# A change to a kernel

A Trainium2 kernel in Tile for eight cores. Each change is traced through the code before it is run; then its result is given, and at the end why.

## The inputs

From the reference program:

~~~python
D_MODEL = 1024
BATCH = 1
SEQ = 256
DEPTH = 2
POOL_WINDOWS = (2, 4, 8, 16)
N_POOL_GROUPS = 4
POOL_GROUP_DIM = 64
POOL_WIDTH = N_POOL_GROUPS * POOL_GROUP_DIM
DIFF_HEADS = 6
DIFF_HEAD_DIM = 64
DIFF_V_DIM = 2 * DIFF_HEAD_DIM
DIFF_QK = 2 * DIFF_HEADS * DIFF_HEAD_DIM
DIFF_WIDTH = DIFF_HEADS * DIFF_V_DIM
DIFF_QBLOCK = 128
CONV_CH = 256
CONV_WIDTH = 31
MOBA_HEADS = 6
MOBA_HEAD_DIM = 128
MOBA_WIDTH = MOBA_HEADS * MOBA_HEAD_DIM
MOBA_BLOCK = 256
MOBA_TOPK = 3
MOBA_QCHUNK = 16
MIX_WIDTH = POOL_WIDTH + DIFF_WIDTH
AB_IN = POOL_WIDTH + 2 * DIFF_QK + DIFF_WIDTH
CD_IN = 2 * CONV_CH + 3 * MOBA_WIDTH
D_FF = -(-8 * D_MODEL // (3 * 256)) * 256
N_AB = (DEPTH + 1) // 2
N_CD = DEPTH // 2
EPS = 1e-6
NEG = -1e30
kernel_name = "hybrid_pool_diffattn_conformer_moba_trunk"
_drawn_inputs = setup_float32
def setup_float32(seed: int = 0) -> dict:
    key = jax.random.key(0)
    ks = jax.random.split(key, 20)
    f32 = jnp.float32
    def nrm(k, shape, s):
        return jax.random.normal(k, shape, f32) * s
    return {
        "x": nrm(ks[0], (BATCH, SEQ, D_MODEL), 1.0),
        "norm_mix_g": 1.0 + nrm(ks[1], (DEPTH, D_MODEL), 0.02),
        "norm_ffn_g": 1.0 + nrm(ks[2], (DEPTH, D_MODEL), 0.02),
        "norm_final_g": 1.0 + nrm(ks[3], (D_MODEL,), 0.02),
        "ab_w_in": nrm(ks[4], (N_AB, D_MODEL, AB_IN), D_MODEL ** -0.5),
        "ab_w_out": nrm(ks[5], (N_AB, MIX_WIDTH, D_MODEL), MIX_WIDTH ** -0.5),
        "pool_w": nrm(ks[6], (N_AB, N_POOL_GROUPS, POOL_GROUP_DIM, POOL_GROUP_DIM), POOL_GROUP_DIM ** -0.5),
        "pool_scale": 1.0 + nrm(ks[7], (N_AB, POOL_WIDTH), 0.02),
        "diff_lambda": nrm(ks[8], (N_AB, 4, DIFF_HEAD_DIM), 0.1),
        "diff_subln_g": 1.0 + nrm(ks[9], (N_AB, DIFF_V_DIM), 0.02),
        "cd_w_in": nrm(ks[10], (N_CD, D_MODEL, CD_IN), D_MODEL ** -0.5),
        "cd_w_out": nrm(ks[11], (N_CD, MIX_WIDTH, D_MODEL), MIX_WIDTH ** -0.5),
        "conv_w": nrm(ks[12], (N_CD, CONV_WIDTH, CONV_CH), CONV_WIDTH ** -0.5),
        "conv_b": nrm(ks[13], (N_CD, CONV_CH), 0.02),
        "conv_ln_g": 1.0 + nrm(ks[14], (N_CD, CONV_CH), 0.02),
        "conv_ln_b": nrm(ks[15], (N_CD, CONV_CH), 0.02),
        "ffn_w_gate": nrm(ks[16], (DEPTH, D_MODEL, D_FF), D_MODEL ** -0.5),
        "ffn_w_up": nrm(ks[17], (DEPTH, D_MODEL, D_FF), D_MODEL ** -0.5),
        "ffn_w_down": nrm(ks[18], (DEPTH, D_FF, D_MODEL), D_FF ** -0.5),
    }
def setup_float32(seed=0):
    import zlib
    import numpy as np
    out = dict(_drawn_inputs(seed))
    spreads = {}
    factors = {'norm_ffn_g': 3.253,
     'norm_final_g': 3.013,
     'pool_scale': 7.182,
     'diff_subln_g': 3.933,
     'conv_b': 5.781,
     'conv_ln_g': 8.0,
     'conv_ln_b': 8.0}
    for name, (base, spread) in spreads.items():
        noise = np.random.default_rng([zlib.crc32(name.encode()), seed]).standard_normal(out[name].shape)
        drawn = base * np.exp(spread * noise) if base else spread * noise
        out[name] = __import__('jax').numpy.asarray(drawn.astype(out[name].dtype))
    for name, factor in factors.items():
        out[name] = (out[name] * factor).astype(out[name].dtype)
    return out
def setup_inputs():
    return {k: jnp.asarray(v).astype(jnp.bfloat16) for k, v in setup_float32(0).items()}
~~~

## The kernel

This version passes the check below.

~~~python
import numpy as np
import ml_dtypes
import concourse.bass as bass
from concourse import mybir
AF = mybir.ActivationFunctionType
ALU = mybir.AluOpType
AX = mybir.AxisListType
BF = mybir.dt.bfloat16
F32 = mybir.dt.float32
ALL = ("core_a", "core_b", "hbm")
EPS = 1e-6
WINDOWS = (2, 4, 8, 16)
def input_shard_spec():
    return {
        "ab_w_out": (None, None, ALL),
        "cd_w_out": (None, None, ALL),
        "ffn_w_gate": (None, None, ALL),
        "ffn_w_up": (None, None, ALL),
        "ffn_w_down": (None, ALL, None),
    }
def _bf(a):
    return np.ascontiguousarray(a.astype(ml_dtypes.bfloat16))
def _consts():
    i = np.arange(128)
    ident = np.eye(128, dtype=np.float32)
    mask = np.where(i[None, :] <= i[:, None], 0.0, -1e30).astype(np.float32)
    c1 = _bf(np.concatenate([ident, mask], axis=1))
    bands = []
    s, t = i[:, None], i[None, :]
    for w in WINDOWS:
        inside = ((t - s) >= 0) & ((t - s) < w)
        first = np.where(inside, 1.0 / np.minimum(t + 1, w), 0.0) - ident
        own = np.where(inside, 1.0 / w, 0.0) - ident
        prev = np.where((t + 128 - s) < w, 1.0 / w, 0.0)
        bands += [first, own, prev]
    cband = _bf(np.concatenate(bands, axis=1))
    wide = np.zeros((128, 15 * 128), np.float32)
    wide[:, 7 * 128:8 * 128] = ident
    sel = np.zeros((128, 8, 128), np.float32)
    for p in range(128):
        for c in range(8):
            sel[p, c, (p % 16) * 8 + c] = 1.0
    same = (i[:, None] // 8 == i[None, :] // 8).astype(np.float32)
    spread = (np.arange(8)[:, None] == (i[None, :] % 8)).astype(np.float32)
    return dict(c1=c1, cband=cband, wide=_bf(wide), sel=_bf(sel.reshape(128, 1024)),
                same=np.ascontiguousarray(same), spread=_bf(spread))
def kernel(tc, ins, outs):
    nc = tc.nc
    groups = [list(range(8))]
    pid = nc.partition_id()
    cst = {k: nc.inline_tensor(v, name="cst_" + k) for k, v in _consts().items()}
    x = ins["x"][0]
    out = outs[0][0]
    from contextlib import ExitStack
    with ExitStack() as es:
        pool = es.enter_context(tc.sbuf_pool(name="sbuf", bufs=1))
        wk = es.enter_context(tc.sbuf_pool(name="work", bufs=2))
        pa = es.enter_context(tc.psum_pool(name="pacc", bufs=4))
        pt = es.enter_context(tc.psum_pool(name="ptr", bufs=2))
        ps = es.enter_context(tc.psum_pool(name="pst", bufs=2))
        names = ["y0", "h0", "r0", "n0", "y1", "h1"]
        land = {(n, X): pool.tile([128, 8, 128], BF, name=f"l_{n}_{X}") for n in names for X in (0, 1)}
        for X in (0, 1):
            land["r1", X] = pool.tile([128, 1024], BF, name=f"l_r1_{X}")
            land["o", X] = pool.tile([128, 8, 128], BF, name=f"l_o_{X}")
        xt = [pool.tile([128, 1024], BF, name=f"x{X}") for X in (0, 1)]
        for X in (0, 1):
            nc.sync.dma_start(out=xt[X][:], in_=x[X * 128:(X + 1) * 128, :])
        for n in ("h0", "n0", "h1"):
            for X in (0, 1):
                land[n + "s", X] = pool.tile([128, 8, 1], F32, name=f"l_{n}s_{X}")
        keys = list(land)
        with tc.collective(replica_groups=groups, shared_outs=[land[k][:] for k in keys], sems=len(keys)) as cc:
            sem = dict(zip(keys, cc.sems))
            def prog(role):
                _role(nc, tc, cc, sem, land, pool, wk, pa, pt, ps, ins, cst, xt, x, out, pid, role)
            with tc.If(pid == 0) as c0:
                prog(0)
            with c0.Else():
                with tc.If(pid == 1) as c1:
                    prog(1)
                with c1.Else():
                    prog(2)
def _role(nc, tc, cc, sem, land, pool, wk, pa, pt, ps, ins, cst, xt, x, out, pid, role):
    attn = role == 2
    mm = nc.tensor.matmul
    act = nc.scalar.activation
    V = nc.vector
    nc.scalar.preload_act_table_set("exp_and_others")
    def sb(shape, dtype, name):
        return pool.tile(shape, dtype, name=f"{name}")
    def tmp(shape, dtype, tag):
        return wk.tile(shape, dtype, name=tag)
    def acc(n=512):
        return pa.tile([128, n], F32, name="acc")
    def tr(n=1024):
        return pt.tile([128, n], BF, name="tr")
    def small(n=512):
        return ps.tile([128, n], F32, name="st")
    c1 = sb([128, 256], BF, "c1")
    nc.scalar.dma_start(out=c1[:], in_=cst["c1"][:, :])
    ident, mask = c1[:, 0:128], c1[:, 128:256]
    nv = 12 if attn else 82
    vr = sb([128, 128], BF, "vr")
    def own(src):
        return src[:, bass.ds(pid * 128, 128)] if attn else src[:, role * 128:(role + 1) * 128]
    nc.scalar.dma_start(out=vr[0:8, :], in_=ins["norm_mix_g"][0].rearrange("(k p) -> k p", p=128))
    nc.scalar.dma_start(out=vr[8:9, :], in_=own(ins["norm_ffn_g"][0:1, :]))
    nc.scalar.dma_start(out=vr[9:10, :], in_=own(ins["norm_mix_g"][1:2, :]))
    nc.scalar.dma_start(out=vr[10:11, :], in_=own(ins["norm_ffn_g"][1:2, :]))
    nc.scalar.dma_start(out=vr[11:12, :], in_=ins["diff_subln_g"][:, :])
    if not attn:
        for r0, n in ((12, "pool_scale"), (14, "conv_b"), (16, "conv_ln_g"), (18, "conv_ln_b")):
            nc.scalar.dma_start(out=vr[r0:r0 + 2, :], in_=ins[n][:, :].rearrange("a (k p) -> (a k) p", p=128))
        nc.scalar.dma_start(out=vr[20:82, :], in_=ins["conv_w"][0].rearrange("a (k p) -> (a k) p", p=128))
    def wload(eng, name, src, k=8):
        f = src.shape[1]
        t = sb([128, k, f], BF, name)
        for k0 in range(0, k, 4):
            eng.dma_start(out=t[:, k0:k0 + 4, :], in_=src[k0 * 128:(k0 + 4) * 128, :].rearrange("(k p) f -> p k f", p=128))
        return t
    w0, w1 = ins["ab_w_in"][0], ins["cd_w_in"][0]
    def load_qkv(name, w, base):
        t = sb([128, 8, 384], BF, name)
        v = w[:, base:base + 2304].rearrange("(k p) (j c) -> p k j c", p=128, j=3)
        for k in range(0, 8, 2):
            for j in range(3):
                nc.sync.dma_start(out=t[:, k:k + 2, j * 128:(j + 1) * 128],
                                  in_=w[k * 128:(k + 2) * 128, bass.ds(pid * 128 + (base + j * 768 - 256), 128)].rearrange("(k p) f -> p k f", p=128))
        return t
    if attn:
        win0 = load_qkv("win0", w0, 256)
    else:
        win0 = wload(nc.sync, "win0", w0[:, role * 128:(role + 1) * 128])
    xc = sb([128, 2, 128], BF, "xc")
    xcol = x[:, bass.ds(pid * 128, 128)] if attn else x[:, role * 128:(role + 1) * 128]
    nc.sync.dma_start(out=xc[:], in_=xcol.rearrange("(k p) f -> p k f", p=128))
    if attn:
        lam_r = sb([128, 256], BF, "lam_r")
        nc.scalar.dma_start(out=lam_r[:], in_=ins["diff_lambda"][:, :, :].rearrange("a b c -> a (b c)").partition_broadcast(128)
                            if False else ins["diff_lambda"][0].flatten().partition_broadcast(128))
    else:
        bands = sb([128, 2, 3, 128], BF, "bands")
        nc.scalar.dma_start(out=bands[:], in_=cst["cband"][:, role * 768:(role + 1) * 768].rearrange("p (g k t) -> p g k t", g=2, k=3))
        pw = sb([128, 128], BF, "pw")
        nc.gpsimd.memset(pw[:], 0.0)
        for g in (0, 1):
            nc.scalar.dma_start(out=pw[g * 64:(g + 1) * 64, g * 64:(g + 1) * 64], in_=ins["pool_w"][0, 2 * role + g])
    wo0 = wload(nc.sync, "wo0", ins["ab_w_out"][0])
    wg, wu, wd = [None, None], [None, None], [None, None]
    def load_ffn(l):
        wg[l] = wload(nc.sync, f"wg{l}", ins["ffn_w_gate"][l])
        wu[l] = wload(nc.sync, f"wu{l}", ins["ffn_w_up"][l])
        d = ins["ffn_w_down"][l]
        t = sb([128, 3, 1024], BF, f"wd{l}")
        for k0 in (0, 1):
            nc.sync.dma_start(out=t[:, k0, :], in_=d[k0 * 128:(k0 + 1) * 128, :])
        nc.sync.dma_start(out=t[0:96, 2, :], in_=d[256:352, :])
        wd[l] = t
    load_ffn(0)
    if attn:
        win1 = load_qkv("win1", w1, 512)
    else:
        win1 = wload(nc.sync, "win1", w1[:, 0:512])
    wo1 = wload(nc.sync, "wo1", ins["cd_w_out"][0])
    load_ffn(1)
    er = sb([128, 1024], BF, "er")
    wide = cst["wide"]
    nc.sync.dma_start(out=er[:], in_=wide[:, bass.ds(896 - pid * 128, 1024)] if attn else wide[:, 896 - role * 128:1920 - role * 128])
    sel = sb([128, 8, 128], BF, "sel")
    nc.sync.dma_start(out=sel[:], in_=cst["sel"][:, :].rearrange("p (c m) -> p c m", c=8))
    same = sb([128, 128], F32, "same")
    nc.sync.dma_start(out=same[:], in_=cst["same"][:, :])
    spread = sb([8, 128], BF, "spread")
    nc.sync.dma_start(out=spread[:], in_=cst["spread"][:, :])
    g8 = sb([8, 128], BF, "g8")
    nc.sync.dma_start(out=g8[:], in_=ins["norm_final_g"][:].rearrange("(c f) -> c f", f=128))
    ones = sb([128, 128], BF, "ones")
    V.memset(ones[:], 1.0)
    vp = tr()
    nc.tensor.transpose(vp[:, 0:nv], vr[0:nv, :], ident[0:nv, 0:nv])
    vec = sb([128, 84], F32, "vec")
    V.tensor_copy(vec[:, 0:nv], vp[:, 0:nv])
    if attn:
        gsub = sb([128, 1], F32, "gsub")
        V.tensor_scalar(gsub[:], vec[:, 11:12], 0.8, None, op0=ALU.mult)
        lp = sb([128, 2, 64], F32, "lp")
        lr = lam_r[:].rearrange("p (a b c) -> p a b c", a=2, b=2)
        V.tensor_tensor(lp[:], lr[:, :, 0, :], lr[:, :, 1, :], op=ALU.mult)
        ls = sb([128, 2], F32, "ls")
        V.tensor_reduce(ls[:], lp[:], axis=AX.X, op=ALU.add)
        le = sb([128, 2], F32, "le")
        act(le[:], ls[:], AF.Exp)
        nlam = sb([128, 1], F32, "nlam")
        V.scalar_tensor_tensor(nlam[:], le[:, 1:2], -0.2, le[:, 0:1], op0=ALU.add, op1=ALU.subtract)
    h = [sb([128, 128], F32, f"h{X}") for X in (0, 1)]
    xcp = tr()
    for X in (0, 1):
        nc.tensor.transpose(xcp[:, X * 128:(X + 1) * 128], xc[:, X, :], ident)
    for X in (0, 1):
        V.tensor_copy(h[X][:], xcp[:, X * 128:(X + 1) * 128])
    def send(key, src, **pat):
        inc = cc.remote_dma_broadcast_einops(land[key][:], src, remote_sem=sem[key], **pat)
        cc.wait_inc(sem[key], inc, acquire=[land[key][:]])
    def gather(n, X, src):
        send((n, X), src, repeat="R p f -> S p R f")
    mhalf = sb([128, 1], F32, "mhalf")
    V.memset(mhalf[:], -0.5)
    def rsqrt(ss, scale, tag):
        m = tmp([128, 1], F32, tag + "m")
        V.tensor_scalar(m[:], ss, scale, EPS, op0=ALU.mult, op1=ALU.add)
        r = tmp([128, 1], F32, tag + "r")
        nc.gpsimd.tensor_tensor(r[:], m[:], mhalf[:], op=ALU.pow)
        return r
    hgp = {}
    def prescale(X, col):
        t = sb([128, 128], F32, f"hgp{col}{X}")
        V.tensor_scalar(t[:], h[X][:], vec[:, col:col + 1], None, op0=ALU.mult)
        hgp[X] = t
    def publish(n, X, p, col):
        hn = sb([128, 128], F32, f"h_{n}{X}")
        V.tensor_tensor(hn[:], p, h[X][:], op=ALU.add)
        hg = sb([128, 128], BF, f"hg_{n}{X}")
        V.scalar_tensor_tensor(hg[:], p, vec[:, col:col + 1], hgp[X][:], op0=ALU.mult, op1=ALU.add)
        gather(n, X, hg[:])
        sq = tmp([128, 128], BF, "sq")
        act(sq[:], hn[:], AF.Square)
        ss = small()
        mm(ss[:, 0:1], sq[:], ones[:, 0:1], start=True, stop=True)
        st = sb([128, 1], F32, f"st_{n}{X}")
        V.tensor_copy(st[:], ss[:, 0:1])
        gather(n + "s", X, st[:])
        h[X] = hn
    def token_rstd(n, X):
        ss = tmp([128, 1], F32, "tss")
        V.tensor_reduce(ss[:], land[n + "s", X][:].rearrange("p r b -> p (r b)"), axis=AX.X, op=ALU.add)
        return rsqrt(ss[:], 1.0 / 1024, "t")
    kT, vS = [None, None], [None, None]
    qz = [None, None]
    if attn:
        for X in (0, 1):
            qz[X] = sb([128, 2, 128], BF, f"qz{X}")
            V.memset(qz[X][:], 0.0)
    def qkv(X, src, win, rstd, qscale, l):
        p = acc()
        for k in range(8):
            mm(p[:, 0:384], src[:, k, :], win[:, k, :], start=(k == 0), stop=(k == 7))
        q = tmp([128, 256], BF, "qk")
        V.tensor_scalar(q[:], p[:, 0:256], rstd[:], None, op0=ALU.mult)
        v = sb([128, 128], BF, f"v{l}{X}")
        act(v[:], p[:, 256:384], AF.Copy, scale=rstd[:])
        t = tr()
        for j in (0, 1):
            nc.tensor.transpose(t[:, j * 128:(j + 1) * 128], q[:, j * 128:(j + 1) * 128], ident)
        qT = sb([128, 128], BF, f"qT{l}{X}")
        k_ = sb([128, 128], BF, f"kT{l}{X}")
        V.tensor_copy(k_[:], t[:, 128:256])
        kT[X], vS[X] = k_, v
        if l == 1:
            act(qT[:], t[:, 0:128], AF.Copy, scale=qscale)
            return [qT[:]]
        for u in (0, 1):
            rows = slice(u * 64, (u + 1) * 64)
            act(qz[X][rows, u, :], t[rows, 0:128], AF.Copy, scale=qscale)
        return [qz[X][:, u, :] for u in (0, 1)]
    def softmax(X, qT, subs):
        nk = 128 * (X + 1)
        s = acc()
        sv = s[:, 0:subs * nk].rearrange("p (s k) -> p s k", s=subs)
        for u in range(subs):
            for kt in range(X + 1):
                o = sv[:, u, kt * 128:(kt + 1) * 128]
                mm(o, qT[u], kT[kt][:], start=True, stop=(kt != X))
                if kt == X:
                    mm(o, ident, mask, start=False, stop=True)
        nm = tmp([128, subs], F32, f"nm{subs}")
        V.tensor_reduce(nm[:], sv, axis=AX.X, op=ALU.max, negate=True)
        P = tmp([128, subs, nk], BF, f"P{subs}{X}")
        sm = tmp([128, subs], F32, f"sm{subs}")
        for u in range(subs):
            act(P[:, u, :], sv[:, u, :], AF.Exp, bias=nm[:, u:u + 1], accum_out=sm[:, u:u + 1])
        ri = tmp([128, subs], F32, f"ri{subs}")
        V.reciprocal(ri[:], sm[:])
        return P, ri
    def transposed(a, n, tag):
        t = tr()
        for j in range(n):
            nc.tensor.transpose(t[:, j * 128:(j + 1) * 128], a[:, j * 128:(j + 1) * 128], ident)
        o = tmp([128, n, 128], BF, tag)
        V.tensor_copy(o[:].rearrange("p a b -> p (a b)"), t[:, 0:n * 128])
        return o
    xT = [None, None]
    def l0_pre(X):
        sq = tmp([128, 1024], BF, "xsq")
        ss = tmp([128, 1], F32, "xss")
        act(sq[:], xt[X][:], AF.Square, accum_out=ss[:])
        r = rsqrt(ss[:], 1.0 / 1024, "x")
        t = tr()
        for k in range(8):
            nc.tensor.transpose(t[:, k * 128:(k + 1) * 128], xt[X][:, k * 128:(k + 1) * 128], ident)
        xT[X] = sb([128, 8, 128], BF, f"xT{X}")
        V.tensor_tensor(xT[X][:], t[:].rearrange("p (k t) -> p k t", k=8),
                        vec[:, 0:8].unsqueeze(2).to_broadcast([128, 8, 128]), op=ALU.mult)
        return r
    def l0_attn(X):
        r = l0_pre(X)
        qT = qkv(X, xT[X], win0, r, 0.125, 0)
        P, ri = softmax(X, qT, 2)
        nk = 128 * (X + 1)
        r1 = tmp([128, 1], F32, "r1n")
        V.tensor_tensor(r1[:], ri[:, 1:2], nlam[:], op=ALU.mult)
        t1 = tmp([128, nk], BF, f"t1{X}")
        V.tensor_scalar(t1[:], P[:, 1, :], r1[:], None, op0=ALU.mult)
        a = tmp([128, nk], BF, f"a{X}")
        V.scalar_tensor_tensor(a[:], P[:, 0, :], ri[:, 0:1], t1[:], op0=ALU.mult, op1=ALU.add)
        aT = transposed(a, X + 1, f"aT{X}")
        o = small()
        for kt in range(X + 1):
            mm(o[:, 0:128], aT[:, kt, :], vS[kt][:], start=(kt == 0), stop=(kt == X))
        sq = tmp([128, 128], BF, "osq")
        ss = tmp([128, 1], F32, "oss")
        act(sq[:], o[:, 0:128], AF.Square, accum_out=ss[:])
        rr = rsqrt(ss[:], 1.0 / 128, "o")
        y = tmp([128, 128], BF, "y")
        V.tensor_scalar(y[:], o[:, 0:128], rr[:], None, op0=ALU.mult)
        t = tr()
        nc.tensor.transpose(t[:, 0:128], y[:], ident)
        yT = sb([128, 128], BF, f"yT0{X}")
        V.tensor_scalar(yT[:], t[:, 0:128], gsub[:], None, op0=ALU.mult)
        gather("y0", X, yT[:])
    uS = [None, None]
    def l0_pool(X):
        r = l0_pre(X)
        p = acc()
        for k in range(8):
            mm(p[:, 0:128], xT[X][:, k, :], win0[:, k, :], start=(k == 0), stop=(k == 7))
        u = sb([128, 128], BF, f"u{X}")
        V.tensor_scalar(u[:], p[:, 0:128], r[:], None, op0=ALU.mult)
        uS[X] = u
        dT = small()
        for g in (0, 1):
            cols = slice(g * 64, (g + 1) * 64)
            if X == 0:
                mm(dT[cols, 0:128], uS[0][:, cols], bands[:, g, 0, :], start=True, stop=True)
            else:
                mm(dT[cols, 0:128], uS[0][:, cols], bands[:, g, 2, :], start=True, stop=False)
                mm(dT[cols, 0:128], uS[1][:, cols], bands[:, g, 1, :], start=False, stop=True)
        d = tmp([128, 128], BF, "dT")
        V.tensor_copy(d[:], dT[:, 0:128])
        yp = small()
        mm(yp[:, 0:128], pw[:], d[:], start=True, stop=True)
        yT = sb([128, 128], BF, f"yT0{X}")
        sc = vec[:, 12 + role:13 + role]
        V.tensor_scalar(yT[:], yp[:, 0:128], sc, None, op0=ALU.mult)
        gather("y0", X, yT[:])
    hb = {}
    def out_proj(X, l):
        Y = land[f"y{l}", X]
        p = small()
        w = wo0 if l == 0 else wo1
        for k in range(8):
            if l == 1 and k < 2:
                rhs = Y[:, 0:2, k * 64:(k + 1) * 64]
                o = p[:, 0:128].rearrange("p (a b) -> p a b", a=2)
            else:
                rhs, o = Y[:, k, :], p[:, 0:128]
            mm(o, w[:, k, :], rhs, start=(k == 0), stop=(k == 7))
        publish(f"h{l}", X, p[:, 0:128], 8 if l == 0 else 10)
        if l == 0:
            prescale(X, 9)
        else:
            hb[X] = sb([128, 128], BF, f"hb{X}")
            act(hb[X][:], h[X][:], AF.Copy)
    def ffn(X, l):
        H = land[f"h{l}", X]
        r = token_rstd(f"h{l}", X)
        rh = tmp([128, 1], F32, "rh")
        V.tensor_scalar(rh[:], r[:], 0.5, None, op0=ALU.mult)
        r2 = tmp([128, 1], F32, "r2")
        V.tensor_tensor(r2[:], r[:], rh[:], op=ALU.mult)
        g, u = acc(), acc()
        for k in range(8):
            mm(g[:, 0:352], H[:, k, :], wg[l][:, k, :], start=(k == 0), stop=(k == 7))
        for k in range(8):
            mm(u[:, 0:352], H[:, k, :], wu[l][:, k, :], start=(k == 0), stop=(k == 7))
        a = tmp([128, 352], BF, "fa")
        th = tmp([128, 352], BF, "fth")
        act(th[:], g[:, 0:352], AF.Tanh, scale=rh[:])
        gs = tmp([128, 352], BF, "fgs")
        V.tensor_scalar(gs[:], g[:, 0:352], r2[:], None, op0=ALU.mult)
        w = tmp([128, 352], BF, "fw")
        V.scalar_tensor_tensor(w[:], th[:], 1.0, gs[:], op0=ALU.add, op1=ALU.mult)
        V.tensor_tensor(a[:], u[:, 0:352], w[:], op=ALU.mult)
        t = tr()
        for j in (0, 1):
            nc.tensor.transpose(t[:, j * 128:(j + 1) * 128], a[:, j * 128:(j + 1) * 128], ident)
        nc.tensor.transpose(t[0:96, 256:384], a[:, 256:352], ident)
        aT = tmp([128, 3, 128], BF, "faT")
        V.tensor_copy(aT[:, 0:2, :].rearrange("p a b -> p (a b)"), t[:, 0:256])
        V.tensor_copy(aT[0:96, 2, :], t[0:96, 256:384])
        kk = [128, 128, 96]
        part = sb([128, 8, 128], BF, f"part{l}{X}")
        if l == 0:
            for half in (0, 1):
                p = acc()
                for dt in range(4):
                    c = (half * 4 + dt) * 128
                    for j in range(3):
                        mm(p[:, dt * 128:(dt + 1) * 128], wd[l][0:kk[j], j, c:c + 128], aT[0:kk[j], j, :],
                           start=(j == 0), stop=(j == 2))
                dst = part[:, half * 4:half * 4 + 4, :].rearrange("p a b -> p (a b)")
                if half == 0:
                    act(dst, p[:], AF.Copy)
                else:
                    V.tensor_copy(dst, p[:])
            send(("r0", X), part[:], rearrange="R p S f -> S p R f")
        else:
            pf = part[:].rearrange("p a b -> p (a b)")
            for half in (0, 1):
                p = acc()
                c = slice(half * 512, half * 512 + 512)
                mm(p[:], hb[X][:], er[:, c], start=True, stop=False)
                for j in range(3):
                    mm(p[:], aT[0:kk[j], j, :], wd[l][0:kk[j], j, c], start=False, stop=(j == 2))
                if half == 0:
                    act(pf[:, c], p[:], AF.Copy)
                else:
                    V.tensor_copy(pf[:, c], p[:])
            send(("r1", X), pf, rearrange="R (S t) f -> S (R t) f")
    def reduce0(X):
        R = land["r0", X]
        p = small()
        for k in range(8):
            mm(p[:, 0:128], ident, R[:, k, :], start=(k == 0), stop=(k == 7))
        publish("n0", X, p[:, 0:128], 9)
        prescale(X, 10)
    def l1_attn(X):
        H = land["n0", X]
        r = token_rstd("n0", X)
        qT = qkv(X, H, win1, r, 128 ** -0.5, 1)
        P, ri = softmax(X, qT, 1)
        nk = 128 * (X + 1)
        a = tmp([128, nk], BF, f"a{X}")
        V.tensor_scalar(a[:], P[:, 0, :], ri[:], None, op0=ALU.mult)
        aT = transposed(a, X + 1, f"aT{X}")
        o = small()
        for kt in range(X + 1):
            mm(o[:, 0:128], vS[kt][:], aT[:, kt, :], start=(kt == 0), stop=(kt == X))
        yT = sb([128, 128], BF, f"yT1{X}")
        V.tensor_copy(yT[:], o[:, 0:128])
        gather("y1", X, yT[:])
    def l1_conv(X):
        t0 = X * 128 + role * 64
        lo = max(t0 - 30, 0)
        n, pad = t0 + 64 - lo, 30 - (t0 - lo)
        segs = []
        pos = lo
        while pos < t0 + 64:
            hx = pos // 128
            end = min((hx + 1) * 128, t0 + 64)
            segs.append((hx, pos - hx * 128, end - pos, pos - lo))
            pos = end
        pr = [acc(), acc()]
        for hx, s, m, o in segs:
            H = land["n0", hx]
            for c in (2, 3, 0, 1):
                for k in range(8):
                    mm(pr[c // 2][:, (c % 2) * 94 + o:(c % 2) * 94 + o + m], win1[:, k, c * 128:(c + 1) * 128],
                       H[:, k, s:s + m], start=(k == 0), stop=(k == 7))
        r = token_rstd("n0", X)
        dr = tmp([128, 128], F32, "cdr")
        V.tensor_scalar(dr[:], ident, r[:], None, op0=ALU.mult)
        rp = small()
        mm(rp[:, 0:128], onesf[:], dr[:], start=True, stop=True)
        act(Rall[:, X * 128:(X + 1) * 128], rp[:, 0:128], AF.Copy)
        Rb = Rall[:, lo:lo + n].unsqueeze(1).to_broadcast([128, 2, n])
        uv = pr[0][:, 0:188].rearrange("p (c t) -> p c t", c=2)[:, :, 0:n]
        bv = pr[1][:, 0:188].rearrange("p (c t) -> p c t", c=2)[:, :, 0:n]
        br = tmp([128, 2, 94], F32, "cbr")
        V.tensor_tensor(br[:, :, 0:n], bv, Rb, op=ALU.mult)
        e = tmp([128, 2, 94], F32, "ce")
        act(e[:, :, 0:n], br[:, :, 0:n], AF.Tanh, scale=0.5)
        ur = tmp([128, 2, 94], F32, "cur")
        V.tensor_tensor(ur[:, :, 0:n], uv, Rb, op=ALU.mult)
        hg = tmp([128, 2, 94], BF, "chg")
        if pad:
            V.memset(hg[:, :, 0:pad], 0.0)
        for c in (0, 1):
            V.scalar_tensor_tensor(hg[:, c, pad:94], e[:, c, 0:n], 1.0, ur[:, c, 0:n], op0=ALU.add, op1=ALU.mult)
        cp = acc()
        for c in (0, 1):
            for j in range(31):
                mm(cp[:, c * 64:(c + 1) * 64], diag[:, j, c, :], hg[:, c, j:j + 64], start=(j == 0), stop=(j == 30))
        cb = tmp([128, 2, 64], BF, "cb")
        act(cb[:, 0, :], cp[:, 0:64], AF.Identity, bias=vec[:, 14:15])
        V.tensor_scalar(cb[:, 1, :], cp[:, 64:128], vec[:, 15:16], None, op0=ALU.add)
        dp = acc()
        for c in (0, 1):
            for c2 in (c, 1 - c):
                mm(dp[:, c * 64:(c + 1) * 64], centre[:, 0 if c2 == c else 1, :], cb[:, c2, :], start=(c2 == c), stop=(c2 != c))
        dq = tmp([128, 2, 64], BF, "cdq")
        act(dq[:].rearrange("p a b -> p (a b)"), dp[:, 0:128], AF.Square)
        va = small()
        for c in (0, 1):
            mm(va[0:64, 0:1], dq[:, c, :], ones[:, 0:1], start=(c == 0), stop=(c == 1))
        vm = tmp([64, 1], F32, "cvm")
        V.tensor_scalar(vm[:], va[0:64, 0:1], 1.0 / 256, EPS, op0=ALU.mult, op1=ALU.add)
        rs = tmp([64, 1], F32, "crs")
        nc.gpsimd.tensor_tensor(rs[:], vm[:], mhalf[0:64, :], op=ALU.pow)
        ds = tmp([64, 64], F32, "cds")
        V.tensor_scalar(ds[:], ident[0:64, 0:64], rs[:], None, op0=ALU.mult)
        rb = small()
        mm(rb[:, 0:64], onesf[0:64, :], ds[:], start=True, stop=True)
        rbs = tmp([128, 64], F32, "crbs")
        act(rbs[:], rb[:, 0:64], AF.Copy)
        z = tmp([128, 2, 64], F32, "cz")
        V.tensor_tensor(z[:], dp[:, 0:128].rearrange("p (c t) -> p c t", c=2), rbs[:].unsqueeze(1).to_broadcast([128, 2, 64]), op=ALU.mult)
        zh = tmp([128, 2, 64], F32, "czh")
        for c in (0, 1):
            V.tensor_scalar(zh[:, c, :], z[:, c, :], lnh[:, c:c + 1], lnh[:, 2 + c:3 + c], op0=ALU.mult, op1=ALU.add)
        tz = tmp([128, 2, 64], F32, "ctz")
        act(tz[:], zh[:], AF.Tanh)
        yT = sb([128, 128], BF, f"yT1{X}")
        fl = lambda t: t[:].rearrange("p a b -> p (a b)")
        V.scalar_tensor_tensor(yT[:], fl(tz), 1.0, fl(zh), op0=ALU.add, op1=ALU.mult)
        gather("y1", X, yT[:])
    def final(X):
        R = land["r1", X]
        p = small()
        for c in range(8):
            mm(p[:, 0:128], sel[:, c, :], R[:, c * 128:(c + 1) * 128], start=(c == 0), stop=(c == 7))
        sq = tmp([128, 128], F32, "zsq")
        ss = tmp([128, 1], F32, "zss")
        act(sq[:], p[:, 0:128], AF.Square, accum_out=ss[:])
        tot = small()
        mm(tot[:, 0:1], same[:], ss[:], start=True, stop=True)
        r = rsqrt(tot[:, 0:1], 1.0 / 1024, "z")
        o = sb([128, 128], BF, f"o{X}")
        V.scalar_tensor_tensor(o[:], p[:, 0:128], r[:], gf[:], op0=ALU.mult, op1=ALU.mult)
        gather("o", X, o[:])
        if role == 0:
            dst = out[X * 128:(X + 1) * 128, :].rearrange("(R t) (c f) -> (t c) R f", R=8, f=128) if False else \
                out[X * 128:(X + 1) * 128, :].flatten().rearrange("(R p f) -> p R f", R=8, p=128)
            nc.sync.dma_start(out=dst, in_=land["o", X][:])
    mixer0 = l0_attn if attn else l0_pool
    mixer1 = l1_attn if attn else l1_conv
    mixer0(0)
    mixer0(1)
    prescale(0, 8)
    prescale(1, 8)
    out_proj(0, 0)
    out_proj(1, 0)
    if not attn:
        diag = sb([128, 31, 2, 128], BF, "diag")
        wh = sb([128, 62], F32, "wh")
        V.tensor_scalar(wh[:], vec[:, 20:82], 0.5, None, op0=ALU.mult)
        for j in range(31):
            for c in (0, 1):
                V.tensor_scalar(diag[:, j, c, :], ident, wh[:, 2 * j + c:2 * j + c + 1], None, op0=ALU.mult)
        centre = sb([128, 2, 128], BF, "centre")
        V.memset(centre[:, 1, :], -1.0 / 256)
        V.tensor_scalar(centre[:, 0, :], ident, -1.0 / 256, None, op0=ALU.add)
        onesf = sb([128, 128], F32, "onesf")
        V.memset(onesf[:], 1.0)
        Rall = sb([128, 256], F32, "Rall")
        lnh = sb([128, 4], F32, "lnh")
        V.tensor_scalar(lnh[:], vec[:, 16:20], 0.5, None, op0=ALU.mult)
    ffn(0, 0)
    ffn(1, 0)
    gp = small()
    mm(gp[:, 0:128], spread[:], g8[:], start=True, stop=True)
    gf = sb([128, 128], F32, "gf")
    V.tensor_copy(gf[:], gp[:, 0:128])
    reduce0(0)
    reduce0(1)
    mixer1(0)
    mixer1(1)
    out_proj(0, 1)
    out_proj(1, 1)
    ffn(0, 1)
    ffn(1, 1)
    final(0)
    final(1)
~~~

## The check

Each version is built for the chip and then run in the instruction-level simulator with its race detector on. The run must end, and the outputs must be finite and agree with the reference within bounds. A version can fail by a data race, a semaphore race, a deadlock, NaN or inf, wrong values, a read of memory that it has not written, or a refusal by the build. The simulator fills memory that was never written with NaN and refuses most reads of bytes that still belong to an earlier tile. Tile gives a tile its slot at its first write; tiles of one tag take their slots in the order in which the code first writes them, while other ready work may be reordered; a deadlock over slots is found when the kernel is built. The race detector takes semaphore waits and drains, with what follows from them, as order. Queue order serves between TensorE's matmuls and transposes, except in the row-tile case below; on another engine it does not order a compute instruction's write after an earlier compute instruction's read, whatever the distance. It also counts as data races, when nothing orders them, two engines on one PSUM bank and 32-partition quadrant, reads included; two matmuls from different row tiles of one tiling mode into one bank and quadrant; and two Pool instructions in which different Q7 cores both read or both write the same 16 partitions, the cores being counted from each operand's start partition. A wait on an engine's compute instruction covers its earlier compute instructions. Most reads of SBUF or PSUM bytes last written under another tensor's name are refused, padding included.

## Change 1, to the kernel above

~~~diff
--- before.py
+++ after.py
@@ -72,8 +72,10 @@
         keys = list(land)
         with tc.collective(replica_groups=groups, shared_outs=[land[k][:] for k in keys], sems=len(keys)) as cc:
             sem = dict(zip(keys, cc.sems))
+            order = {mybir.EngineType.PE, mybir.EngineType.Activation, mybir.EngineType.DVE, mybir.EngineType.Pool}
             def prog(role):
-                _role(nc, tc, cc, sem, land, pool, wk, pa, pt, ps, ins, cst, xt, x, out, pid, role)
+                with tc.manual_schedule(engines=order):
+                    _role(nc, tc, cc, sem, land, pool, wk, pa, pt, ps, ins, cst, xt, x, out, pid, role)
             with tc.If(pid == 0) as c0:
                 prog(0)
             with c0.Else():
@@ -225,6 +227,7 @@
         gather(n, X, hg[:])
         sq = tmp([128, 128], BF, "sq")
         act(sq[:], hn[:], AF.Square)
+        yield
         ss = small()
         mm(ss[:, 0:1], sq[:], ones[:, 0:1], start=True, stop=True)
         st = sb([128, 1], F32, f"st_{n}{X}")
@@ -245,43 +248,53 @@
         p = acc()
         for k in range(8):
             mm(p[:, 0:384], src[:, k, :], win[:, k, :], start=(k == 0), stop=(k == 7))
+        yield
+        r = rstd() if callable(rstd) else rstd
         q = tmp([128, 256], BF, "qk")
-        V.tensor_scalar(q[:], p[:, 0:256], rstd[:], None, op0=ALU.mult)
+        V.tensor_scalar(q[:], p[:, 0:256], r[:], None, op0=ALU.mult)
         v = sb([128, 128], BF, f"v{l}{X}")
-        act(v[:], p[:, 256:384], AF.Copy, scale=rstd[:])
+        act(v[:], p[:, 256:384], AF.Copy, scale=r[:])
+        yield
         t = tr()
         for j in (0, 1):
             nc.tensor.transpose(t[:, j * 128:(j + 1) * 128], q[:, j * 128:(j + 1) * 128], ident)
-        qT = sb([128, 128], BF, f"qT{l}{X}")
         k_ = sb([128, 128], BF, f"kT{l}{X}")
         V.tensor_copy(k_[:], t[:, 128:256])
         kT[X], vS[X] = k_, v
         if l == 1:
+            qT = sb([128, 128], BF, f"qT{l}{X}")
             act(qT[:], t[:, 0:128], AF.Copy, scale=qscale)
-            return [qT[:]]
-        for u in (0, 1):
-            rows = slice(u * 64, (u + 1) * 64)
-            act(qz[X][rows, u, :], t[rows, 0:128], AF.Copy, scale=qscale)
-        return [qz[X][:, u, :] for u in (0, 1)]
-    def softmax(X, qT, subs):
+            qTs[X] = [qT[:]]
+        else:
+            for u in (0, 1):
+                rows = slice(u * 64, (u + 1) * 64)
+                act(qz[X][rows, u, :], t[rows, 0:128], AF.Copy, scale=qscale)
+            qTs[X] = [qz[X][:, u, :] for u in (0, 1)]
+        yield
+    qTs = [None, None]
+    def softmax(X, subs, res):
+        qT = qTs[X]
         nk = 128 * (X + 1)
         s = acc()
         sv = s[:, 0:subs * nk].rearrange("p (s k) -> p s k", s=subs)
         for u in range(subs):
             for kt in range(X + 1):
                 o = sv[:, u, kt * 128:(kt + 1) * 128]
-                mm(o, qT[u], kT[kt][:], start=True, stop=(kt != X))
                 if kt == X:
-                    mm(o, ident, mask, start=False, stop=True)
+                    mm(o, ident, mask, start=True, stop=False)
+                mm(o, qT[u], kT[kt][:], start=(kt != X), stop=True)
+        yield
         nm = tmp([128, subs], F32, f"nm{subs}")
         V.tensor_reduce(nm[:], sv, axis=AX.X, op=ALU.max, negate=True)
+        yield
         P = tmp([128, subs, nk], BF, f"P{subs}{X}")
         sm = tmp([128, subs], F32, f"sm{subs}")
         for u in range(subs):
             act(P[:, u, :], sv[:, u, :], AF.Exp, bias=nm[:, u:u + 1], accum_out=sm[:, u:u + 1])
+        yield
         ri = tmp([128, subs], F32, f"ri{subs}")
         V.reciprocal(ri[:], sm[:])
-        return P, ri
+        res += [P, ri]
     def transposed(a, n, tag):
         t = tr()
         for j in range(n):
@@ -290,22 +303,26 @@
         V.tensor_copy(o[:].rearrange("p a b -> p (a b)"), t[:, 0:n * 128])
         return o
     xT = [None, None]
+    xr = [None, None]
     def l0_pre(X):
         sq = tmp([128, 1024], BF, "xsq")
         ss = tmp([128, 1], F32, "xss")
         act(sq[:], xt[X][:], AF.Square, accum_out=ss[:])
-        r = rsqrt(ss[:], 1.0 / 1024, "x")
+        xr[X] = rsqrt(ss[:], 1.0 / 1024, "x")
         t = tr()
         for k in range(8):
             nc.tensor.transpose(t[:, k * 128:(k + 1) * 128], xt[X][:, k * 128:(k + 1) * 128], ident)
         xT[X] = sb([128, 8, 128], BF, f"xT{X}")
         V.tensor_tensor(xT[X][:], t[:].rearrange("p (k t) -> p k t", k=8),
                         vec[:, 0:8].unsqueeze(2).to_broadcast([128, 8, 128]), op=ALU.mult)
-        return r
+        yield
+    def l0_attn_in(X):
+        yield from l0_pre(X)
+        yield from qkv(X, xT[X], win0, xr[X], 0.125, 0)
     def l0_attn(X):
-        r = l0_pre(X)
-        qT = qkv(X, xT[X], win0, r, 0.125, 0)
-        P, ri = softmax(X, qT, 2)
+        res = []
+        yield from softmax(X, 2, res)
+        P, ri = res
         nk = 128 * (X + 1)
         r1 = tmp([128, 1], F32, "r1n")
         V.tensor_tensor(r1[:], ri[:, 1:2], nlam[:], op=ALU.mult)
@@ -313,14 +330,18 @@
         V.tensor_scalar(t1[:], P[:, 1, :], r1[:], None, op0=ALU.mult)
         a = tmp([128, nk], BF, f"a{X}")
         V.scalar_tensor_tensor(a[:], P[:, 0, :], ri[:, 0:1], t1[:], op0=ALU.mult, op1=ALU.add)
+        yield
         aT = transposed(a, X + 1, f"aT{X}")
+        yield
         o = small()
         for kt in range(X + 1):
             mm(o[:, 0:128], aT[:, kt, :], vS[kt][:], start=(kt == 0), stop=(kt == X))
+        yield
         sq = tmp([128, 128], BF, "osq")
         ss = tmp([128, 1], F32, "oss")
         act(sq[:], o[:, 0:128], AF.Square, accum_out=ss[:])
         rr = rsqrt(ss[:], 1.0 / 128, "o")
+        yield
         y = tmp([128, 128], BF, "y")
         V.tensor_scalar(y[:], o[:, 0:128], rr[:], None, op0=ALU.mult)
         t = tr()
@@ -328,15 +349,18 @@
         yT = sb([128, 128], BF, f"yT0{X}")
         V.tensor_scalar(yT[:], t[:, 0:128], gsub[:], None, op0=ALU.mult)
         gather("y0", X, yT[:])
+        yield
     uS = [None, None]
+    def l0_pool_in(X):
+        yield from l0_pre(X)
     def l0_pool(X):
-        r = l0_pre(X)
         p = acc()
         for k in range(8):
             mm(p[:, 0:128], xT[X][:, k, :], win0[:, k, :], start=(k == 0), stop=(k == 7))
         u = sb([128, 128], BF, f"u{X}")
-        V.tensor_scalar(u[:], p[:, 0:128], r[:], None, op0=ALU.mult)
+        V.tensor_scalar(u[:], p[:, 0:128], xr[X][:], None, op0=ALU.mult)
         uS[X] = u
+        yield
         dT = small()
         for g in (0, 1):
             cols = slice(g * 64, (g + 1) * 64)
@@ -347,12 +371,13 @@
                 mm(dT[cols, 0:128], uS[1][:, cols], bands[:, g, 1, :], start=False, stop=True)
         d = tmp([128, 128], BF, "dT")
         V.tensor_copy(d[:], dT[:, 0:128])
+        yield
         yp = small()
         mm(yp[:, 0:128], pw[:], d[:], start=True, stop=True)
         yT = sb([128, 128], BF, f"yT0{X}")
-        sc = vec[:, 12 + role:13 + role]
-        V.tensor_scalar(yT[:], yp[:, 0:128], sc, None, op0=ALU.mult)
+        V.tensor_scalar(yT[:], yp[:, 0:128], vec[:, 12 + role:13 + role], None, op0=ALU.mult)
         gather("y0", X, yT[:])
+        yield
     hb = {}
     def out_proj(X, l):
         Y = land[f"y{l}", X]
@@ -365,39 +390,48 @@
             else:
                 rhs, o = Y[:, k, :], p[:, 0:128]
             mm(o, w[:, k, :], rhs, start=(k == 0), stop=(k == 7))
-        publish(f"h{l}", X, p[:, 0:128], 8 if l == 0 else 10)
+        yield from publish(f"h{l}", X, p[:, 0:128], 8 if l == 0 else 10)
         if l == 0:
             prescale(X, 9)
         else:
             hb[X] = sb([128, 128], BF, f"hb{X}")
             act(hb[X][:], h[X][:], AF.Copy)
-    def ffn(X, l):
+        yield
+    gu = [None, None]
+    def ffn_in(X, l):
         H = land[f"h{l}", X]
+        g, u = acc(), acc()
+        for k in range(8):
+            mm(g[:, 0:352], H[:, k, :], wg[l][:, k, :], start=(k == 0), stop=(k == 7))
         r = token_rstd(f"h{l}", X)
         rh = tmp([128, 1], F32, "rh")
         V.tensor_scalar(rh[:], r[:], 0.5, None, op0=ALU.mult)
         r2 = tmp([128, 1], F32, "r2")
         V.tensor_tensor(r2[:], r[:], rh[:], op=ALU.mult)
-        g, u = acc(), acc()
-        for k in range(8):
-            mm(g[:, 0:352], H[:, k, :], wg[l][:, k, :], start=(k == 0), stop=(k == 7))
+        yield
         for k in range(8):
             mm(u[:, 0:352], H[:, k, :], wu[l][:, k, :], start=(k == 0), stop=(k == 7))
-        a = tmp([128, 352], BF, "fa")
         th = tmp([128, 352], BF, "fth")
         act(th[:], g[:, 0:352], AF.Tanh, scale=rh[:])
         gs = tmp([128, 352], BF, "fgs")
         V.tensor_scalar(gs[:], g[:, 0:352], r2[:], None, op0=ALU.mult)
         w = tmp([128, 352], BF, "fw")
         V.scalar_tensor_tensor(w[:], th[:], 1.0, gs[:], op0=ALU.add, op1=ALU.mult)
+        yield
+        a = tmp([128, 352], BF, "fa")
         V.tensor_tensor(a[:], u[:, 0:352], w[:], op=ALU.mult)
+        gu[X] = a
+        yield
+    def ffn_out(X, l):
+        a = gu[X]
         t = tr()
         for j in (0, 1):
             nc.tensor.transpose(t[:, j * 128:(j + 1) * 128], a[:, j * 128:(j + 1) * 128], ident)
         nc.tensor.transpose(t[0:96, 256:384], a[:, 256:352], ident)
         aT = tmp([128, 3, 128], BF, "faT")
         V.tensor_copy(aT[:, 0:2, :].rearrange("p a b -> p (a b)"), t[:, 0:256])
-        V.tensor_copy(aT[0:96, 2, :], t[0:96, 256:384])
+        act(aT[0:96, 2, :], t[0:96, 256:384], AF.Copy)
+        yield
         kk = [128, 128, 96]
         part = sb([128, 8, 128], BF, f"part{l}{X}")
         if l == 0:
@@ -413,6 +447,7 @@
                     act(dst, p[:], AF.Copy)
                 else:
                     V.tensor_copy(dst, p[:])
+                yield
             send(("r0", X), part[:], rearrange="R p S f -> S p R f")
         else:
             pf = part[:].rearrange("p a b -> p (a b)")
@@ -426,30 +461,38 @@
                     act(pf[:, c], p[:], AF.Copy)
                 else:
                     V.tensor_copy(pf[:, c], p[:])
+                yield
             send(("r1", X), pf, rearrange="R (S t) f -> S (R t) f")
+        yield
     def reduce0(X):
         R = land["r0", X]
         p = small()
         for k in range(8):
             mm(p[:, 0:128], ident, R[:, k, :], start=(k == 0), stop=(k == 7))
-        publish("n0", X, p[:, 0:128], 9)
+        yield from publish("n0", X, p[:, 0:128], 9)
         prescale(X, 10)
+        yield
+    def l1_attn_in(X):
+        yield from qkv(X, land["n0", X], win1, lambda: token_rstd("n0", X), 128 ** -0.5, 1)
     def l1_attn(X):
-        H = land["n0", X]
-        r = token_rstd("n0", X)
-        qT = qkv(X, H, win1, r, 128 ** -0.5, 1)
-        P, ri = softmax(X, qT, 1)
+        res = []
+        yield from softmax(X, 1, res)
+        P, ri = res
         nk = 128 * (X + 1)
         a = tmp([128, nk], BF, f"a{X}")
         V.tensor_scalar(a[:], P[:, 0, :], ri[:], None, op0=ALU.mult)
+        yield
         aT = transposed(a, X + 1, f"aT{X}")
+        yield
         o = small()
         for kt in range(X + 1):
             mm(o[:, 0:128], vS[kt][:], aT[:, kt, :], start=(kt == 0), stop=(kt == X))
         yT = sb([128, 128], BF, f"yT1{X}")
         V.tensor_copy(yT[:], o[:, 0:128])
         gather("y1", X, yT[:])
-    def l1_conv(X):
+        yield
+    cv = [None, None]
+    def l1_conv_in(X):
         t0 = X * 128 + role * 64
         lo = max(t0 - 30, 0)
         n, pad = t0 + 64 - lo, 30 - (t0 - lo)
@@ -467,6 +510,7 @@
                 for k in range(8):
                     mm(pr[c // 2][:, (c % 2) * 94 + o:(c % 2) * 94 + o + m], win1[:, k, c * 128:(c + 1) * 128],
                        H[:, k, s:s + m], start=(k == 0), stop=(k == 7))
+        yield
         r = token_rstd("n0", X)
         dr = tmp([128, 128], F32, "cdr")
         V.tensor_scalar(dr[:], ident, r[:], None, op0=ALU.mult)
@@ -487,6 +531,10 @@
             V.memset(hg[:, :, 0:pad], 0.0)
         for c in (0, 1):
             V.scalar_tensor_tensor(hg[:, c, pad:94], e[:, c, 0:n], 1.0, ur[:, c, 0:n], op0=ALU.add, op1=ALU.mult)
+        cv[X] = hg
+        yield
+    def l1_conv(X):
+        hg = cv[X]
         cp = acc()
         for c in (0, 1):
             for j in range(31):
@@ -494,6 +542,7 @@
         cb = tmp([128, 2, 64], BF, "cb")
         act(cb[:, 0, :], cp[:, 0:64], AF.Identity, bias=vec[:, 14:15])
         V.tensor_scalar(cb[:, 1, :], cp[:, 64:128], vec[:, 15:16], None, op0=ALU.add)
+        yield
         dp = acc()
         for c in (0, 1):
             for c2 in (c, 1 - c):
@@ -503,6 +552,7 @@
         va = small()
         for c in (0, 1):
             mm(va[0:64, 0:1], dq[:, c, :], ones[:, 0:1], start=(c == 0), stop=(c == 1))
+        yield
         vm = tmp([64, 1], F32, "cvm")
         V.tensor_scalar(vm[:], va[0:64, 0:1], 1.0 / 256, EPS, op0=ALU.mult, op1=ALU.add)
         rs = tmp([64, 1], F32, "crs")
@@ -513,6 +563,7 @@
         mm(rb[:, 0:64], onesf[0:64, :], ds[:], start=True, stop=True)
         rbs = tmp([128, 64], F32, "crbs")
         act(rbs[:], rb[:, 0:64], AF.Copy)
+        yield
         z = tmp([128, 2, 64], F32, "cz")
         V.tensor_tensor(z[:], dp[:, 0:128].rearrange("p (c t) -> p c t", c=2), rbs[:].unsqueeze(1).to_broadcast([128, 2, 64]), op=ALU.mult)
         zh = tmp([128, 2, 64], F32, "czh")
@@ -524,17 +575,21 @@
         fl = lambda t: t[:].rearrange("p a b -> p (a b)")
         V.scalar_tensor_tensor(yT[:], fl(tz), 1.0, fl(zh), op0=ALU.add, op1=ALU.mult)
         gather("y1", X, yT[:])
+        yield
     def final(X):
         R = land["r1", X]
-        p = small()
+        p = acc()
         for c in range(8):
             mm(p[:, 0:128], sel[:, c, :], R[:, c * 128:(c + 1) * 128], start=(c == 0), stop=(c == 7))
+        yield
         sq = tmp([128, 128], F32, "zsq")
         ss = tmp([128, 1], F32, "zss")
         act(sq[:], p[:, 0:128], AF.Square, accum_out=ss[:])
+        yield
         tot = small()
         mm(tot[:, 0:1], same[:], ss[:], start=True, stop=True)
         r = rsqrt(tot[:, 0:1], 1.0 / 1024, "z")
+        yield
         o = sb([128, 128], BF, f"o{X}")
         V.scalar_tensor_tensor(o[:], p[:, 0:128], r[:], gf[:], op0=ALU.mult, op1=ALU.mult)
         gather("o", X, o[:])
@@ -542,42 +597,52 @@
             dst = out[X * 128:(X + 1) * 128, :].rearrange("(R t) (c f) -> (t c) R f", R=8, f=128) if False else \
                 out[X * 128:(X + 1) * 128, :].flatten().rearrange("(R p f) -> p R f", R=8, p=128)
             nc.sync.dma_start(out=dst, in_=land["o", X][:])
-    mixer0 = l0_attn if attn else l0_pool
-    mixer1 = l1_attn if attn else l1_conv
-    mixer0(0)
-    mixer0(1)
-    prescale(0, 8)
-    prescale(1, 8)
-    out_proj(0, 0)
-    out_proj(1, 0)
-    if not attn:
-        diag = sb([128, 31, 2, 128], BF, "diag")
-        wh = sb([128, 62], F32, "wh")
+    def run(*steps):
+        live = [[d, g] for d, g in steps]
+        while live:
+            for one in list(live):
+                if one[0] > 0:
+                    one[0] -= 1
+                elif next(one[1], StopIteration) is StopIteration:
+                    live.remove(one)
+    def setup1():
+        prescale(0, 8)
+        prescale(1, 8)
+        gp = small()
+        mm(gp[:, 0:128], spread[:], g8[:], start=True, stop=True)
+        V.tensor_copy(gf[:], gp[:, 0:128])
+        if attn:
+            return
         V.tensor_scalar(wh[:], vec[:, 20:82], 0.5, None, op0=ALU.mult)
         for j in range(31):
             for c in (0, 1):
                 V.tensor_scalar(diag[:, j, c, :], ident, wh[:, 2 * j + c:2 * j + c + 1], None, op0=ALU.mult)
-        centre = sb([128, 2, 128], BF, "centre")
         V.memset(centre[:, 1, :], -1.0 / 256)
         V.tensor_scalar(centre[:, 0, :], ident, -1.0 / 256, None, op0=ALU.add)
+        V.memset(onesf[:], 1.0)
+        V.tensor_scalar(lnh[:], vec[:, 16:20], 0.5, None, op0=ALU.mult)
+    gf = sb([128, 128], F32, "gf")
+    if not attn:
+        diag = sb([128, 31, 2, 128], BF, "diag")
+        wh = sb([128, 62], F32, "wh")
+        centre = sb([128, 2, 128], BF, "centre")
         onesf = sb([128, 128], F32, "onesf")
-        V.memset(onesf[:], 1.0)
         Rall = sb([128, 256], F32, "Rall")
         lnh = sb([128, 4], F32, "lnh")
-        V.tensor_scalar(lnh[:], vec[:, 16:20], 0.5, None, op0=ALU.mult)
-    ffn(0, 0)
-    ffn(1, 0)
-    gp = small()
-    mm(gp[:, 0:128], spread[:], g8[:], start=True, stop=True)
-    gf = sb([128, 128], F32, "gf")
-    V.tensor_copy(gf[:], gp[:, 0:128])
-    reduce0(0)
-    reduce0(1)
-    mixer1(0)
-    mixer1(1)
-    out_proj(0, 1)
-    out_proj(1, 1)
-    ffn(0, 1)
-    ffn(1, 1)
-    final(0)
-    final(1)
+    in0, mix0 = (l0_attn_in, l0_attn) if attn else (l0_pool_in, l0_pool)
+    in1, mix1 = (l1_attn_in, l1_attn) if attn else (l1_conv_in, l1_conv)
+    run((0, in0(0)), (0, in0(1)))
+    run((0, mix0(0)), (0, mix0(1)))
+    setup1()
+    run((0, out_proj(0, 0)), (1, out_proj(1, 0)))
+    run((0, ffn_in(0, 0)))
+    run((0, ffn_in(1, 0)), (2, ffn_out(0, 0)))
+    run((0, ffn_out(1, 0)))
+    run((0, reduce0(0)), (1, reduce0(1)))
+    run((0, in1(0)), (0, in1(1)))
+    run((0, mix1(0)), (0, mix1(1)))
+    run((0, out_proj(0, 1)), (1, out_proj(1, 1)))
+    run((0, ffn_in(0, 1)))
+    run((0, ffn_in(1, 1)), (2, ffn_out(0, 1)))
+    run((0, ffn_out(1, 1)))
+    run((0, final(0)), (1, final(1)))
~~~

### Trace

1. The hunks, in order.
 - `prog` wraps `_role` in `tc.manual_schedule(engines=order)` for PE, Activation, DVE and Pool.
 - `publish` becomes a generator, with a `yield` before `ss = small()`.
 - `qkv` yields, accepts a callable `rstd`, stores its result in `qTs[X]`, and makes tile `qT` only for l == 1.
 - `softmax` puts the mask matmul first and returns through `res`.
 - `l0_pre` stores `xr[X]`. The mixers split into `_in` and main parts.
 - `ffn` splits into `ffn_in` and `ffn_out` joined by `gu[X]`; `aT[0:96, 2, :]` is now copied by ScalarE.
 - `l1_conv` splits, with `cv[X]` between the parts.
 - `final` takes `p` from `acc` (4 slots) instead of `small` (2 slots).
 - `run` interleaves generators. `setup1` gathers the prescales, `gf`, `diag`, `centre`, `onesf` and `lnh`.

2. Does a generator get called without being driven? `publish` is called only as `yield from publish(...)` in `out_proj` and `reduce0`. `l0_pre`, `qkv` and `softmax` are likewise reached through `yield from`. `_role` has no `yield` of its own, so it executes directly. In `run`, a bare `yield` gives None, and exhaustion gives the default `StopIteration`, which removes the entry. Every generator is drained.

3. Are the handed-over values set before use? In `l0_attn_in`, the arguments `xT[X]` and `xr[X]` are evaluated after `yield from l0_pre(X)` ends. `kT`, `vS` and `qTs` for both X are complete when `run((0, in0(0)), (0, in0(1)))` returns, before `softmax(1)` reads `kT[0]` and `kT[1]`. In `l0_pool(1)`, `uS[0]` is set on the first round, before the `dT` matmuls of the second. `gu[0]` is filled by `run((0, ffn_in(0, 0)))`, and `ffn_out(0, 0)` reads it lazily. All are bound.

4. Softmax accumulation. For X=1, subs=2, one bank holds four 128-column regions. Region kt=0 uses start=True, stop=True. Region kt=1 gets `mm(o, ident, mask, start=True, stop=False)`, then the product with `start=(kt != X)`, that is False. PSUM rules in the Trainium skill say a first_mm matmul clears written-bits over the whole bank but leaves the data. Finished regions therefore keep their values, and the open region's second matmul finds the bits its mask matmul has just set, so it adds. No yield separates the pair. The sum is the same as before, and -1e30 stays finite.

5. Slots of tag `acc`, 4. Could ordered queues with interleaving need a fifth?
 - `l1_conv_in(0)` first writes `pr[1]`, `pr[0]`; `l1_conv_in(1)` writes two more before any is read: exactly 4. Earlier holders are the two halves of `ffn_out(1, 0)`, whose copies stand earlier in program order.
 - `l1_conv`: cp0, cp1, dp0, dp1. Each replaces one of the four `pr` tiles, whose readers (`br`, `ur`) come before.
 - `ffn_in(1, 0)` with delay 2 on `ffn_out(0, 0)`: round 0 makes g1, rounds 1 and 2 complete u1 and `a`, and round 2 also does the transposes. Rounds 3 and 4 make the down-projection halves, after the reads of g1 and u1.
 - `final`: two tiles. No wait points to a later instruction.

6. Slots of tag `st`, 2.
 - `l0_attn`: o0 and o1 are held together through square and scale. No third small tile occurs before `y` has read them; `gp` in `setup1` comes after.
 - `l0_pool`: dT0, dT1, then yp0 needs dT0, whose copy to `d` is earlier.
 - `out_proj` with delay 1: p0; then ss0 in round 1; then p1, which needs p0. Its readers `hn` and `hg` were issued in round 0. Then ss1 replaces ss0, after the `st` copy.
 - `l1_conv`: va0, va1, then rb0 replaces va0 after `vm` read it; rb1 likewise takes va1.
 - The slot order always frees before it reuses.

7. Slots of `tr` in PSUM, 2: each use is written and drained within one segment; vp and xcp were copied out before. The two-slot work tags `qk`, `P20`, `osq`, `or`, `fa`, `chg`, `cb`, `cdq` and `zsq` have at most one live tile per X. `chg` lives from `l1_conv_in` into `l1_conv`, two tiles in total. Work tag `tr` from `rsqrt(..., "t")` belongs to another pool and is consumed in its own segment.

8. Could in-order queues deadlock across cores? The engine that executes `cc.wait_inc` is not printed, so take the severe reading, in which a wait blocks Pool right behind its send. The send order is then decisive. Role 2 and roles 0 and 1 both send y0 X=0, then X=1, because both mixers run in lockstep. `out_proj` gives h0,0, h0s,0, h0,1, h0s,1 everywhere. The `ffn`, `reduce0` and `final` code is common. `y1` is again 0 then 1. Pool `pow` calls for both X in `l0_attn` and `l1_conv` precede the first gather. Each wait needs only sends at the same or an earlier place in every core's list, so no cycle forms.

9. Names written before reads. `gf`, `diag`, `wh`, `centre`, `onesf` and `lnh` are created before the first `run` and written in `setup1`, ahead of `l1_conv_in` and `final`. Does `Rall` have a hole? For role 0, X=1: t0=128, lo=98, n=94, so columns 98:192 are read. Columns 0:128 come from X=0's second segment, which precedes X=1's second segment. For role 1, X=0: lo=34, n=94 reads 34:128, just written; X=1 reads 162:256. Covered.

10. The changed publication state. `hgp[X]` from `prescale(X, 8)` is read in the first segment of `publish`; `prescale(X, 9)` runs after `publish` has set `h[X] = hn`. `hb[X]` in layer 1 also reads the new `h[X]`. X=0 and X=1 use different keys and tiles, so the stagger does not mix them.

11. The new ScalarE copy out of `t` shares a bank with VectorE's copy of `t[:, 0:256]`. Is that a bank conflict? Both access one tile, and Tile orders two engines on one bank within a tensor, reads included. Only rows 0:96 of slice 2 are written, and the matmul reads `aT[0:kk[j], j, :]` with kk[2]=96. The operands are PSUM in and SBUF out on ScalarE, which is legal. `final`'s wider pool changes only the bank.

12. Space: tile sizes are unchanged, and on attention cores the two layer-0 `qT` tiles disappear. PSUM stays at 4+2+2 banks.

13. Weighing: no fault followed from any step. The riskiest new state is the exact fill of four `acc` slots in `l1_conv_in` under fixed engine order; it closes because the earlier `part` copies and the later `br` and `ur` reads all precede the next first write. The internals of `manual_schedule` and of the collective are not printed and carry the remaining doubt. The forecast is that the version passes.

Verdict before the run: it passes the check (chance of passing: 84 in 100).

### Result

The version passed the check.

## Why change 1 passed

A near version deadlocked:

~~~text
concourse.bass_interp.DeadlockException: Deadlock detected!
Tile st_1160 (needed by I-1161, InstMatmult from kernel.py::590) is waiting for a slot of tag 'st' (without tag= or offset=, a tile's tag is its name) of pool 'pst' (bufs=2); all of that tag's slots are held by st_1139, st_1151.
If the tiles on a line above must be live at the same time, raise bufs= for their tag or give some of them another tag.
Core 0, ins I-1163, InstTensorScalarPtr from kernel.py::213 deadlocked waiting for instruction I-1161, InstMatmult from kernel.py::590 to complete in instruction I-1163
[cut]
~~~

From that version to this one:

~~~diff
--- before.py
+++ after.py
@@ -579,5 +579,5 @@
     def final(X):
         R = land["r1", X]
-        p = small()
+        p = acc()
         for c in range(8):
             mm(p[:, 0:128], sel[:, c, :], R[:, c * 128:(c + 1) * 128], start=(c == 0), stop=(c == 7))
~~~

The place closest to breaking is `final`, where `p` stays live until `V.scalar_tensor_tensor(o[:], p[:, 0:128], r[:], ...)`, while `r` comes from `tot = small()`. With `run((0, final(0)), (1, final(1)))`, round 0 writes X=0's `p`, round 1 writes X=1's `p`, and round 2 wants X=0's `tot`. Three tiles are then live at once.

In the near version all three had tag `st`, with 2 slots. The message says st_1160, needed by the matmul I-1161, waits while st_1139 and st_1151 hold both slots. Counted from the diff's hunk, whose `def final(X):` is line 579, line 590 is `mm(tot[:, 0:1], ...)`, so st_1160 is the first `tot` and the two holders are the `p` tiles. X=0's `p` is released only after the read that needs `r`, hence `tot`: a cycle. The TensorScalarPtr I-1163 waiting on I-1161, at line 213, is the first instruction of `rsqrt`.

`p = acc()` breaks it: both `p` tiles take tag `acc` (4 slots, whose earlier readers come first), leaving the 2 `st` slots to the `tot` tiles. In the earlier kernel `final(0)` ended before `final(1)` began, so the order `p`, `tot`, `p`, `tot` needed only two slots.

The rule, from the checker's description and the message: tiles of a tag get slots in the code's first-write order, and a new one needs a slot whose holder's readers can finish.

On a chip. No chip run of this version is shown, and a pass in the simulator leaves that open.

The trace in hindsight. The forecast was right. Step 5 came nearest the deciding fact with "`final`: two tiles" in `acc`, but no step traced `tot` beside the two live `p` tiles; step 6 omits `final`.

Step 11 is false: "`final`'s wider pool changes only the bank". It also cuts the `st` tiles live at the third round from three to one. Step 5 is false in "Earlier holders are the two halves of `ffn_out(1, 0)`": the four slots hold the halves of `ffn_out(0, 0)` as well, four tiles, all read earlier.

Step 8 rested on a guess about `cc.wait_inc`: by default it executes nothing and holds no engine. The result settles the doubts about `manual_schedule` and the collective for this run.

To carry over. When code that ran one half after another is interleaved by generators, count, round by round, the tiles of each pool tag that are live together, including one whose last reader depends on a tile of the same tag not yet written.
